# A change to a kernel

A Trainium2 kernel in Tile for eight cores. Each change is traced through the code before it is run; then its result is given, and at the end why.

## The inputs

From the reference program:

~~~python
D_MODEL = 2048
BATCH = 1
SEQ = 512
DEPTH = 1
CHUNK = 64
WINDOW = 128
WINDOW_CHUNKS = WINDOW // CHUNK
ROPE_THETA = 10000.0
EPS = 1e-6
Q_BLOCK = 128
MASK_VALUE = -1e30
A_HEADS = 16
A_KV_HEADS = 2
A_HEAD_DIM = 64
A_WIDTH = A_HEADS * A_HEAD_DIM
B_HEADS = 8
B_Q_LORA = 512
B_KV_LORA = 256
B_NOPE = 128
B_ROPE = 64
B_V = 128
B_WIDTH = B_HEADS * B_V
MIX_WIDTH = A_WIDTH + B_WIDTH
A_Q_COLS = A_WIDTH
A_K_COLS = A_KV_HEADS * A_HEAD_DIM
A_V_COLS = A_KV_HEADS * A_HEAD_DIM
A_G_COLS = A_WIDTH
B_CQ_COLS = B_Q_LORA
B_CKV_COLS = B_KV_LORA
B_KR_COLS = B_ROPE
B_G_COLS = B_WIDTH
IN_COLS = A_Q_COLS + A_K_COLS + A_V_COLS + A_G_COLS + B_CQ_COLS + B_CKV_COLS + B_KR_COLS + B_G_COLS
kernel_name = "hybrid_swa_sink_mla_gated_block"
_drawn_inputs = setup_float32
def setup_float32(seed: int = 0) -> dict:
    key = jax.random.key(0)
    ks = jax.random.split(key, 10)
    f32 = jnp.float32
    x = jax.random.normal(ks[0], (BATCH, SEQ, D_MODEL), f32)
    norm_in_w = 1.0 + 0.02 * jax.random.normal(ks[1], (D_MODEL,), f32)
    w_in = jax.random.normal(ks[2], (D_MODEL, IN_COLS), f32) * D_MODEL ** -0.5
    sinks_a = jax.random.normal(ks[3], (A_HEADS,), f32)
    q_a_norm_w = 1.0 + 0.02 * jax.random.normal(ks[4], (B_Q_LORA,), f32)
    w_q_b = jax.random.normal(ks[5], (B_Q_LORA, B_HEADS * (B_NOPE + B_ROPE)), f32) * B_Q_LORA ** -0.5
    kv_a_norm_w = 1.0 + 0.02 * jax.random.normal(ks[6], (B_KV_LORA,), f32)
    w_kv_b = jax.random.normal(ks[7], (B_KV_LORA, B_HEADS * (B_NOPE + B_V)), f32) * B_KV_LORA ** -0.5
    w_out = jax.random.normal(ks[8], (MIX_WIDTH, D_MODEL), f32) * MIX_WIDTH ** -0.5
    final_norm_w = 1.0 + 0.02 * jax.random.normal(ks[9], (D_MODEL,), f32)
    return {"x": x, "norm_in_w": norm_in_w, "w_in": w_in, "sinks_a": sinks_a,
            "q_a_norm_w": q_a_norm_w, "w_q_b": w_q_b, "kv_a_norm_w": kv_a_norm_w,
            "w_kv_b": w_kv_b, "w_out": w_out, "final_norm_w": final_norm_w}
def setup_float32(seed=0):
    import zlib
    import numpy as np
    out = dict(_drawn_inputs(seed))
    spreads = {}
    factors = {'norm_in_w': 8.0,
     'sinks_a': 8.0,
     'q_a_norm_w': 8.0,
     'kv_a_norm_w': 8.0,
     'final_norm_w': 2.786}
    for name, (base, spread) in spreads.items():
        noise = np.random.default_rng([zlib.crc32(name.encode()), seed]).standard_normal(out[name].shape)
        drawn = base * np.exp(spread * noise) if base else spread * noise
        out[name] = __import__('jax').numpy.asarray(drawn.astype(out[name].dtype))
    for name, factor in factors.items():
        out[name] = (out[name] * factor).astype(out[name].dtype)
    return out
def setup_inputs():
    return {k: jnp.asarray(v).astype(jnp.bfloat16) for k, v in setup_float32(0).items()}
~~~

## The kernel

This version passes the check below. Parts that the changes do not touch are left out, as marked.

~~~python
import numpy as np
import concourse.bass as bass
from concourse import mybir
from concourse.libnrt import PhysicalAddress
from concourse.replica_groups import get_dma_mask_from_physical, logical_to_physical_core_id
F32 = mybir.dt.float32
F16 = mybir.dt.float16
BF16 = mybir.dt.bfloat16
ALU = mybir.AluOpType
ACTF = mybir.ActivationFunctionType
AX = mybir.AxisListType
GROUPS = [list(range(8))]
EPS = 1e-6
S = 512
P = 128
ALL8 = ("core_a", "core_b", "hbm")
G4 = ("core_b", "hbm")
TILE_OF = {(0, 0): 0, (1, 0): 1, (1, 1): 2, (0, 1): 3}
SCHEDULE = """
selects stat1 lat_send0 diag1 rin_bc1 lat_sq0 lat_send1 lat_sq1 loads_a q_0 lsq_mm lsq_send loads_b exp_table
q_4 hn3 q_8 hk q_tab hn0 k_mm hn2 q_12 rq rk_dg vb_mm q_raw hn1 k_raw g2_0 vb_ev rk_mm q_cos q_rot k_rope
kn_mm rk_ev q_sin rqp q_bd g2_4 v_order kn_ev wqr_cp A0S A1S kr_mm A0M qr_mm kr_ev A1M va_mm A0X kr_rot g2_8
qr_ev kr_rope va_ev g2_12 loads_d A0N A1X qr_rot A0T qr_rope qn_mm kr_order1 g2_th A1N kr_order0 A0E g3_0
qn_ev g2_sil A0V B0S0 A0G B0S1 B1S1 B0M0 g3_4 B0M1 B0X0 B1M1 B0X1 A1T B1S0 A1E B0N0 g3_8 B0N1 B1X1 B1M0 B0T1
B0T0 B1N1 A1V B0E1 g3_12 B0E0 B1X0 A1G B1T1 B1N0 g3_th B0V0 B0V1 o1a B1E1 g3_sil B0G B1T0 o0a B1E0 sqrt_table
B1V0 B1V1 o2a B1G o0b o1b ys0 o2b ys1 o3a ys2 yr0 o3b yf0 yr1 ys3 yr2 yf1 yf2 yr3 yf3
"""
ON_POOL = ('hn1',)
ON_VECTOR = ('B0E0', 'B1E0', 'k_raw', 'qr_ev')
def input_shard_spec():
    return {
        "w_q_b": (None, G4),
        "w_kv_b": (None, G4),
        "w_out": (None, ALL8),
        "sinks_a": (G4,),
        "final_norm_w": (ALL8,),
    }
def _tables():
    pos = np.arange(S, dtype=np.float32)
    inv = (1.0 / (np.float32(10000.0) ** (np.arange(0, 64, 2, dtype=np.float32) / np.float32(64)))).astype(np.float32)
    ang = pos[:, None] * inv[None, :]
    cos = np.concatenate([np.cos(ang).T] * 4, 0)
    sin = np.concatenate([np.sin(ang).T] * 4, 0)
    rot = np.zeros((P, P), np.float32)
    for m in range(P):
        if m % 64 < 32:
            rot[m + 32, m] = -1.0
        else:
            rot[m - 32, m] = 1.0
    eye = np.eye(P, dtype=np.float32)
    small = np.concatenate([eye, 0.5 * eye, rot], 1)
    full = np.concatenate([cos, sin], 1)[0:32]
    mask = []
    for hf in range(2):
        toks = np.concatenate([np.arange(P) + P * hf, np.arange(P) + P * (3 - hf)])
        m = np.zeros((8, 3 * P), np.float32)
        for j in range(2):
            for q in range(P):
                m[toks[P * j + q] // 64, P * j + q] = 65504.0
        if hf == 0:
            m[0, 2 * P:] = 1.0
        mask.append(m)
    f = lambda a: np.ascontiguousarray(a).astype(np.float16)
    return f(small), f(full), f(np.concatenate(mask, 0))
def kernel(tc, ins, outs):
    with tc.sbuf_pool(name="sb", bufs=1) as sb, tc.psum_pool(name="ps", bufs=8) as pp, tc.manual_schedule():
        _body(tc, ins, outs, sb, pp)
def _body(tc, ins, outs, sb, pp):
    nc = tc.nc
    out = outs[0]
    x, w_in = ins["x"], ins["w_in"]
    names = ("small", "full", "mask")
    small_d, full_d, mask_d = [nc.inline_tensor(a, "tab_" + n) for a, n in zip(_tables(), names)]
    def bank(name):
        return pp.tile([P, 512], F32, name=name, tag="b")
    def st(shape, dt, name):
        return sb.tile(shape, dt, name=name)
    xs = st([P, 2, 2048], BF16, "xs")
    W = [st([P, 16, 256], BF16, f"w{i}") for i in range(4)]
    Wkr = st([P, 16, 64], BF16, "wkr")
    small = st([P, 3 * P], F16, "small")
    full32 = st([32, 1024], F16, "full32")
    full = st([P, 1024], F16, "full")
    maskL = st([8, 3 * P], F16, "maskL")
    nrm = st([16, P], BF16, "nrm")
    nrm2 = st([6, P], BF16, "nrm2")
    wqb = st([P, 4, 384], BF16, "wqb")
    wkvb = st([P, 2, 512], BF16, "wkvb")
    wout = st([P, 16, 256], BF16, "wout")
    xsl = st([P, 4, 256], BF16, "xsl")
    fwB = st([P, 256], BF16, "fwb")
    skb = st([P, 4], BF16, "skb")
    ident = small[:, 0:P]
    hident = small[:, P:2 * P]
    rotm = small[:, 2 * P:3 * P]
    ones16 = st([P, 256], F16, "ones16")
    nc.vector.memset(ones16[:], 1.0)
    nw = st([P, 24], F32, "nw")
    nc.vector.memset(nw[:], 1.0)
    act0 = st([P, 1], F32, "act0")
    nc.scalar.dma_start(out=small[:], in_=small_d[:, :])
    nc.scalar.activation(out=act0[:], in_=nw[:, 0:1], func=ACTF.Sqrt)
    nc.scalar.dma_start(out=nrm[:], in_=ins["norm_in_w"].rearrange("(k p) -> k p", p=P))
    nc.scalar.dma_start(out=full32[:], in_=full_d[:, :])
    r = nc.sync.partition_id()
    hf = nc.sync.snap(r // 4)
    g = nc.sync.snap(r % 4)
    tA = nc.sync.snap(hf * P)
    tB = nc.sync.snap(384 - hf * P)
    win_v = w_in.rearrange("(k p) c -> p k c", p=P)
    for j, off in enumerate((tA, tB)):
        for c in range(2):
            nc.sync.dma_start(out=xs[:, j, 1024 * c:1024 * c + 1024], in_=x[0, bass.ds(off, P), 1024 * c:1024 * c + 1024])
    lat_off = nc.sync.snap(g * 256 + 2304 - ((g + 1) // 4) * 2048, min_val=1024, max_val=2816)
    g256 = nc.sync.snap(g * 256)
    for c in range(4):
        nc.sync.dma_start(out=W[0][:, 4 * c:4 * c + 4, :], in_=win_v[:, 4 * c:4 * c + 4, bass.ds(lat_off, 256)])
    for c in range(2):
        nc.sync.dma_start(out=W[1][:, 8 * c:8 * c + 8, :], in_=win_v[:, 8 * c:8 * c + 8, bass.ds(g256, 256)])
    mhalf = st([P, 4], F32, "mhalf")
    nc.gpsimd.memset(mhalf[:], -0.5)
    pid_g = nc.gpsimd.partition_id()
    nc.gpsimd.dma_start(out=nrm2[0:4, :], in_=ins["q_a_norm_w"].rearrange("(k p) -> k p", p=P))
    nc.gpsimd.dma_start(out=nrm2[4:6, :], in_=ins["kv_a_norm_w"].rearrange("(k p) -> k p", p=P))
    nc.gpsimd.dma_start(out=maskL[:], in_=mask_d[bass.ds(nc.gpsimd.snap((pid_g // 4) * 8), 8), :])
    nc.gpsimd.dma_start(out=skb[:], in_=ins["sinks_a"][:].unsqueeze(0).broadcast_to([P, 4]))
    epsc = st([P, 1], F32, "epsc")
    nc.vector.memset(epsc[:], EPS)
    onesb = st([P, 1], BF16, "onesb")
    nc.vector.memset(onesb[:], 1.0)
    kbm = st([8, S], F32, "kbm")
    nc.vector.memset(kbm[:], -65504.0)
    qrM = [st([P, 256], F16, f"qrM{h}") for h in range(2)]
    kM = [st([P, S], F16, f"kM{h}") for h in range(2)]
    for h in range(2):
        other = slice(64 - 64 * h, P - 64 * h)
        nc.gpsimd.memset(qrM[h][other, :], 0.0)
        nc.gpsimd.memset(kM[h][other, :], 0.0)
    maskA = st([8, 64], BF16, "maskA")
    nc.vector.memset(maskA[:], -1e30)
    Qbd = st([P, 2, 4, P], F16, "Qbd")
    nc.vector.memset(Qbd[:], 0.0)
    ka = st([P, 64 + S], F16, "ka")
    kb = st([P, 64 + S], F16, "kb")
    kTw = [st([P, 192], F16, f"kTw{j}") for j in range(2)]
    nc.vector.memset(ka[:, 0:64], 0.0)
    nc.vector.memset(kb[:, 0:64], 0.0)
    vTp = st([P, 64 + S], F16, "vTp")
    nc.vector.memset(vTp[:, 0:64], 0.0)
    nc.gpsimd.affine_select(out=kM[1][0:8, :].rearrange("p (c k) -> p c k", k=64), in_=kbm[:].rearrange("p (c k) -> p c k", k=64),
                            pattern=[[1, 8], [0, 64]], compare_op=ALU.is_gt, fill=0.0, base=0, channel_multiplier=-1)
    nc.gpsimd.tensor_copy(out=kM[0][64:72, :], in_=kM[1][0:8, :])
    nc.gpsimd.tensor_copy(out=qrM[0][64:72, :], in_=maskL[:, 0:256])
    nc.gpsimd.tensor_copy(out=qrM[1][0:8, :], in_=maskL[:, 0:256])
    lat = st([P, 4, P], F16, "lat")
    latA = st([P, 8, 512], F16, "latA")
    lsq = st([P, 4], F32, "lsq")
    lsqA = st([P, 8, 4], F32, "lsqA")
    krs = st([P, 64], F16, "krs")
    krA = st([P, 8, 64], F16, "krA")
    mA = [st([P, 2, P], F16, f"mA{j}") for j in range(2)]
    mB = [st([P, 2, P], F16, f"mB{j}") for j in range(2)]
    mAA = [st([P, 8, 256], F16, f"mAA{j}") for j in range(2)]
    mBA = [st([P, 8, 256], F16, f"mBA{j}") for j in range(2)]
    yA = [st([P, 8, 258], BF16, f"yA{t}") for t in range(4)]
    with tc.collective(replica_groups=GROUPS, shared_outs=[latA[:, :, 0:256], latA[:, :, 256:512]] + [t[:] for t in [lsqA, krA] + mAA + mBA + yA], sems=20) as cc:
        sems = list(cc.sems)
        def bcast(dst, src):
            s = sems.pop(0)
            dst = dst if isinstance(dst, bass.AP) else dst[:]
            inc = cc.remote_dma_broadcast_einops(dst, src, remote_sem=s, repeat="R p f -> S p R f")
            cc.wait_inc(s, inc, acquire=[dst])
        def gather(dst):
            sem = sems.pop(0)
            read = {}
            for arm in tc.SwitchCoreId([mybir.EngineType.Pool], n=128):
                rank = arm.logical % 8
                chip = [logical_to_physical_core_id(arm.logical - rank + i) for i in range(8)]
                to = PhysicalAddress.from_phys(chip[0])
                masks = [get_dma_mask_from_physical(c, chip[0]) for c in chip]
                if rank == 0:
                    cc.wait_inc(sem, sum(m.bit_count() for m in masks[1:]), acquire=[dst[:, 1:8, :]])
                    continue
                n = masks[rank].bit_count()
                if n not in read:
                    read[n] = sems.pop(0)
                cc.remote_dma(dst[:, rank, :].bitcast(F32), dst[:, 0, :].bitcast(F32), remote_sem=sem, pid=to.pnc, routing_id=to.rid, dma_engine_mask=masks[rank], local_sem=read[n])
                cc.wait_inc(read[n], n, acquire_for_writing=[dst[:, 0, :]])
        pid = nc.partition_id()
        pids = [e.partition_id() for e in (nc.vector, nc.scalar, nc.sync)]
        hft = nc.tensor.snap(pid // 4)
        gt = nc.tensor.snap(pid % 4)
        gv = nc.vector.snap(pid % 4)
        woff = [nc.tensor.snap(hft * P), nc.tensor.snap(384 - hft * P)]
        woff2 = [nc.tensor.snap(hft * P + 64), nc.tensor.snap(448 - hft * P)]
        hfv = nc.vector.snap(pid // 4)
        wv = [nc.vector.snap(hfv * P), nc.vector.snap(384 - hfv * P)]
        warm = bank("warm")
        def keep_warm(n):
            for _ in range(n):
                nc.tensor.matmul(warm[:, 0:256], ones16[:, 0:P], ones16[:], start=True, stop=True)
        keep_warm(10)
        mine = st([P, 512], F16, "mine")
        rep = st([32, 4, 32], F16, "rep")
        nc.vector.tensor_copy(out=rep[:], in_=ident[0:32, 0:32].unsqueeze(1).broadcast_to([32, 4, 32]))
        def b2(ap):
            return ap.unsqueeze(1).broadcast_to([P, 2, 256])
# ... lines 208 to 216 left out
        def xsq(j, c, e):
            xv = xs[:, j, 512 * c:512 * c + 512]
            acc = ssq[:, j, c:c + 1]
            if e == "a":
                nc.scalar.activation(out=junk[e][:], in_=xv, func=ACTF.Square, accum_out=acc)
            else:
                nc.vector.scalar_tensor_tensor(out=junk[e][:], in0=xv, scalar=1.0, in1=xv, op0=ALU.mult, op1=ALU.mult, accum_out=acc)
        def xred(j):
            nc.vector.tensor_reduce(out=ms[:, j:j + 1], in_=ssq[:, j, :], axis=AX.X, op=ALU.add)
        def xsqrt(j):
            nc.scalar.activation(out=rin[:, j:j + 1], in_=ms[:, j:j + 1], func=ACTF.Sqrt, scale=1.0 / 2048, bias=epsc[:])
        def xdg(j):
            nc.vector.reciprocal(out=rin[:, j:j + 1], in_=rin[:, j:j + 1])
            nc.vector.tensor_scalar(out=dgx[:, j, :], in0=ident, scalar1=rin[:, j:j + 1], scalar2=None, op0=ALU.mult)
        tpx = {}
        def xtr(j, c2):
            for c in (2 * c2, 2 * c2 + 1):
                tpx[j, c] = tp = bank(f"tp{j}{c}")
                for k in range(4):
                    kt = 4 * c + k
                    nc.tensor.matmul(tp[:, P * k:P * k + P], xs[:, j, P * kt:P * kt + P], ident, start=True, stop=True)
        def xev(j, c, e):
            tp = tpx[j, c]
            if e == "v":
                nc.vector.tensor_tensor(out=hR[:, 4 * c:4 * c + 4, P * j:P * j + P], in0=tp[:].rearrange("p (k q) -> p k q", q=P),
                                        in1=nw[:, 4 * c:4 * c + 4].unsqueeze(2).broadcast_to([P, 4, P]), op=ALU.mult)
            else:
                for k in range(4):
                    kt = 4 * c + k
                    nc.scalar.mul(hR[:, kt, P * j:P * j + P], tp[:, P * k:P * k + P], nw[:, kt:kt + 1])
# ... lines 247 to 280 left out
        def latmm(j, c):
            for kt in range(4 * c, 4 * c + 4):
                for cb in range(2):
                    nc.tensor.matmul(lps[j][cb][:, 0:P], W[0][:, kt, P * cb:P * cb + P], hR[:, kt, P * j:P * j + P], start=kt == 0, stop=kt == 15)
        def rin_bc(j):
            js = slice(P * j, P * j + P)
            nc.tensor.matmul(rbp[:, js], ones16[:, 0:P], dgx[:, j, :], start=True, stop=True)
            nc.scalar.copy(out=rinB[:, js], in_=rbp[:, js])
# ... lines 289 to 302 left out
        T = {}
        steps = {}
        def step(f):
            steps[f.__name__] = f
            return f
        def nat(t):
            v = t.rearrange("p (t k) -> p t k", k=P)
            return v[:, 0:4:3, :], v[:, 1:3, :]
        def latk(gg, cb, f):
            return latA[:, 4 * f + gg, :].rearrange("p (j c t) -> p j c t", j=2, c=2)[:, :, cb, :]
        def ev(name, o, i):
            (nc.vector.tensor_copy if name in ON_VECTOR else nc.scalar.copy)(out=o, in_=i)
        sql = st([P, 2, 256], BF16, "sql")
        rk2 = st([P, 2], F32, "rk2")
        def lat_send(j):
            js = slice(P * j, P * j + P)
            for cb in range(2):
                nc.vector.scalar_tensor_tensor(out=lat[:, 2 * j + cb, :], in0=lps[j][cb][:, 0:P], scalar=lw[:, cb:cb + 1], in1=rinB[:, js], op0=ALU.mult, op1=ALU.mult)
            bcast(latA[:, :, 256 * j:256 * j + 256], lat[:, 2 * j:2 * j + 2, :].rearrange("p a b -> p (a b)"))
        def lat_sq(j):
            js = slice(P * j, P * j + P)
            for cb in range(2):
                nc.scalar.activation(out=sql[:, cb, js], in_=lps[j][cb][:, 0:P], func=ACTF.Square)
        for j in range(2):
            steps[f"lat_send{j}"] = lambda j=j: lat_send(j)
            steps[f"lat_sq{j}"] = lambda j=j: lat_sq(j)
        @step
        def stat1():
            xred(1)
            xsqrt(1)
        @step
        def diag1():
            xdg(1)
            nc.vector.tensor_tensor(out=rin2[:], in0=rin[:], in1=rin[:], op=ALU.mult)
        @step
        def rin_bc1():
            rin_bc(1)
        def normalise(c):
            kc = slice(4 * c, 4 * c + 4)
            if f"hn{c}" in ON_POOL:
                for k in range(4 * c, 4 * c + 4, 2):
                    nc.gpsimd.tensor_tensor(out=hT[:, k:k + 2, :], in0=hR[:, k:k + 2, :], in1=b2(rinB[:]), op=ALU.mult)
            else:
                nc.vector.tensor_tensor(out=hT[:, kc, :], in0=hR[:, kc, :], in1=rinB[:].unsqueeze(1).broadcast_to([P, 4, 256]), op=ALU.mult)
        for c in range(4):
            steps[f"hn{c}"] = lambda c=c: normalise(c)
        @step
        def lsq_mm():
            T["sps"] = sps = bank("sps")
            for j in range(2):
                for cb in range(2):
                    nc.tensor.matmul(sps[:, j:j + 1], sql[:, cb, P * j:P * j + P], onesb[:], start=cb == 0, stop=cb == 1)
        @step
        def lsq_send():
            sps = T["sps"]
            nc.vector.tensor_tensor(out=lsq[:, 0:2], in0=sps[:, 0:2], in1=rin2[:], op=ALU.mult)
            nc.scalar.activation(out=rk2[:], in_=lsq[:, 0:2], func=ACTF.Sqrt, scale=1.0 / 256, bias=epsc[:])
            nc.vector.reciprocal(out=lsq[:, 2:4], in_=rk2[:])
            bcast(lsqA, lsq[:])
        def wload(i, k0, k1, gate=None):
            base = {1: 0, 2: 1280, 3: 3136}[i]
            if gate is not None:
                nc.vector.tensor_copy(out=W[i][:, k0, 0:1], in_=gate)
            nc.sync.dma_start(out=W[i][:, k0:k1, :], in_=win_v[:, k0:k1, bass.ds(nc.sync.snap(g256 + base), 256)])
        @step
        def loads_a():
            nc.vector.tensor_copy(out=wkvb[:, 0, 0:1], in_=lat[:, 3, 0:1])
            nc.sync.dma_start(out=wkvb[:], in_=ins["w_kv_b"].rearrange("(k p) c -> p k c", p=P))
        @step
        def loads_b():
            wload(2, 0, 4, lsq[:, 2:3])
            for i in range(4):
                nc.sync.dma_start(out=full[32 * i:32 * i + 32, :], in_=full_d[:, :])
            wload(2, 4, 8)
            nc.sync.dma_start(out=Wkr[:], in_=win_v[:, :, 3072:3136])
            nc.sync.dma_start(out=wqb[:], in_=ins["w_q_b"].rearrange("(k p) c -> p k c", p=P))
            wload(2, 8, 16)
            wload(3, 0, 16)
        @step
        def loads_d():
            nc.vector.tensor_copy(out=xsl[0:64, 0, 0:1], in_=krs[0:64, 32:33])
            nc.sync.dma_start(out=xsl[:], in_=x[0].rearrange("(t p) c -> p t c", p=P)[:, :, bass.ds(nc.sync.snap(r * 256), 256)])
            nc.sync.dma_start(out=fwB[:], in_=ins["final_norm_w"][:].unsqueeze(0).broadcast_to([P, 256]))
            wout_v = ins["w_out"].rearrange("(k p) c -> p k c", p=P)
            for c in range(2):
                nc.sync.dma_start(out=wout[:, 8 * c:8 * c + 8, :], in_=wout_v[:, 8 * c:8 * c + 8, :])
        @step
        def exp_table():
            act1 = st([P, 1], F32, "act1")
            nc.scalar.activation(out=act1[:], in_=act0[:], func=ACTF.Exp)
        krw = st([64, 64], F16, "krw")
        kt1 = st([64, 64], F16, "kt1")
        kt2 = st([64, 64], F16, "kt2")
        g64 = nc.vector.snap(gv * 64)
        hK = st([P, 16, 64], F16, "hK")
        @step
        def hk():
            gp = nc.gpsimd.snap((pid % 4) * 64)
            for k in (0, 8):
                nc.gpsimd.tensor_tensor(out=hK[:, k:k + 8, :], in0=hR[:, k:k + 8, bass.ds(gp, 64)], in1=rinB[:, bass.ds(gp, 64)].unsqueeze(1).broadcast_to([P, 8, 64]), op=ALU.mult)
        @step
        def kr_mm():
            krp = bank("krp")
            for kt in range(16):
                nc.tensor.matmul(krp[0:64, 0:64], Wkr[:, kt, :], hK[:, kt, :], start=kt == 0, stop=kt == 15)
            T["krp"] = krp
        @step
        def kr_ev():
            ev("kr_ev", krw[:], T["krp"][0:64, 0:64])
        @step
        def kr_rot():
            T["krr"] = krr = bank("krr")
            nc.tensor.matmul(krr[0:64, 0:64], rotm[0:64, 0:64], krw[:], start=True, stop=True)
        @step
        def kr_rope():
            krr = T["krr"]
            nc.vector.tensor_tensor(out=kt1[:], in0=krw[:], in1=mine[0:64, 0:256][:, bass.ds(g64, 64)], op=ALU.mult)
            nc.vector.tensor_tensor(out=kt2[:], in0=krr[0:64, 0:64], in1=mine[0:64, 256:512][:, bass.ds(g64, 64)], op=ALU.mult)
            for h in range(2):
                nc.vector.tensor_tensor(out=krs[64 * h:64 * h + 64, :], in0=kt1[:], in1=kt2[:], op=ALU.add)
            bcast(krA, krs[:])
        def kr_order(h):
            pr = slice(64 * h, 64 * h + 64)
            v = kM[h][pr].rearrange("p (c k) -> p c k", k=64)
            nc.gpsimd.tensor_copy(out=v[:, 0:2, :], in_=krA[pr, 0:2, :])
            nc.gpsimd.tensor_copy(out=v[:, 2:6, :], in_=krA[pr, 4:8, :])
            nc.gpsimd.tensor_copy(out=v[:, 6:8, :], in_=krA[pr, 2:4, :])
        for h in range(2):
            steps[f"kr_order{h}"] = lambda h=h: kr_order(h)
        sel = st([P, 3, 2, 64], F16, "sel")
        sk4 = st([P, 2, 2], F32, "sk4")
        nsk4 = st([P, 2, 2], F32, "nsk4")
        def selm(i):
            return sel[:, i].rearrange("p a b -> p (a b)")
        @step
        def selects():
            kvo = nc.gpsimd.snap(((pid % 4) // 2) * 64)
            for i, (src, f) in enumerate(((ident, 0.125), (rotm, 0.125), (ident, 1.0))):
                for a in range(2):
                    nc.gpsimd.tensor_scalar(out=sel[:, i, a, :], in0=src[:, bass.ds(kvo, 64)], scalar1=f, scalar2=None, op0=ALU.mult)
            for h in range(2):
                pr = slice(64 * h, 64 * h + 64)
                sv = skb[pr, :].rearrange("p (a b) -> p b a", b=2)[:, h:h + 1, :].broadcast_to([64, 2, 2])
                nc.gpsimd.tensor_copy(out=sk4[pr], in_=sv)
                nc.gpsimd.tensor_scalar(out=nsk4[pr], in0=sv, scalar1=-1.0, scalar2=None, op0=ALU.mult)
        qraw = st([P, 2, 256], F16, "qraw")
        qt1 = st([P, 2, 256], F16, "qt1")
        qt2 = st([P, 2, 256], F16, "qt2")
        def qproj(k0):
            if k0 == 0:
                T["q"] = [bank("qps0"), bank("qps1")]
            for kt in range(k0, k0 + 4):
                for cb in range(2):
                    nc.tensor.matmul(T["q"][cb][:, 0:256], W[1][:, kt, P * cb:P * cb + P], hR[:, kt, :], start=kt == 0, stop=kt == 15)
        for k0 in range(0, 16, 4):
            steps[f"q_{k0}"] = lambda k0=k0: qproj(k0)
        mineR = st([P, 512], F16, "mineR")
        @step
        def q_tab():
            nc.vector.tensor_tensor(out=mineR[:].rearrange("p (a b) -> p a b", a=2), in0=mine[:].rearrange("p (a b) -> p a b", a=2), in1=b2(rinB[:]), op=ALU.mult)
        @step
        def q_raw():
            for cb in range(2):
                ev("q_raw", qraw[:, cb, :], T["q"][cb][:, 0:256])
        @step
        def q_cos():
            nc.vector.tensor_tensor(out=qt1[:], in0=qraw[:], in1=b2(mineR[:, 0:256]), op=ALU.mult)
        @step
        def q_rot():
            T["qrot"] = bank("qrot")
            nc.tensor.matmul(T["qrot"][:], rotm, qraw[:].rearrange("p a b -> p (a b)"), start=True, stop=True)
        @step
        def q_sin():
            nc.vector.tensor_tensor(out=qt2[:], in0=T["qrot"][:].rearrange("p (a b) -> p a b", a=2), in1=b2(mineR[:, 256:512]), op=ALU.mult)
        @step
        def q_bd():
            for h in range(2):
                pr = slice(64 * h, 64 * h + 64)
                nc.vector.tensor_tensor(out=Qbd[pr, :, :, 64 * h:64 * h + 64], in0=qt1[pr].rearrange("p a (c q) -> p a c q", q=64),
                                        in1=qt2[pr].rearrange("p a (c q) -> p a c q", q=64), op=ALU.add)
        k16 = st([P, 2, S], F16, "k16")
        VA = st([P, 4, P], F16, "VA")
        @step
        def v_order():
            for f in range(2):
                nc.gpsimd.tensor_copy(out=nat(vTp[:, 64:])[f], in_=latk(3, 1, f))
        @step
        def k_mm():
            T["k"] = [bank("kps"), bank("kps2")]
            for i in range(2):
                for f in range(2):
                    nc.tensor.matmul(nat(T["k"][i][:])[f], selm(i), latk(3, 0, f), start=True, stop=True)
        @step
        def k_raw():
            if "k_raw" in ON_VECTOR:
                nc.vector.tensor_tensor(out=ka[:, 64:], in0=T["k"][0][:], in1=full[:, 0:512], op=ALU.mult)
                nc.vector.tensor_tensor(out=kb[:, 64:], in0=T["k"][1][:], in1=full[:, 512:1024], op=ALU.mult)
                return
            for i in range(2):
                nc.scalar.copy(out=k16[:, i, :], in_=T["k"][i][:])
        @step
        def k_rope():
            if "k_raw" not in ON_VECTOR:
                nc.vector.tensor_tensor(out=ka[:, 64:], in0=k16[:, 0, :], in1=full[:, 0:512], op=ALU.mult)
                nc.vector.tensor_tensor(out=kb[:, 64:], in0=k16[:, 1, :], in1=full[:, 512:1024], op=ALU.mult)
            for j in range(2):
                nc.vector.tensor_tensor(out=kTw[j][:], in0=ka[:, bass.ds(wv[j], 192)], in1=kb[:, bass.ds(wv[j], 192)], op=ALU.add)
        @step
        def va_mm():
            T["va"] = vps = bank("vps")
            for j in range(2):
                for c in range(2):
                    nc.tensor.matmul(vps[:, P * (2 * j + c):P * (2 * j + c) + P], vTp[:, bass.ds((woff, woff2)[c][j], P)], selm(2), start=True, stop=True)
        @step
        def va_ev():
            ev("va_ev", VA[:], T["va"][:].rearrange("p (a b) -> p a b", a=4))
        rk = st([P, 4], F32, "rk")
# ... lines 520 to 523 left out
        @step
        def rk_dg():
            nc.vector.tensor_copy(out=rk[:, 0:4:3], in_=lsqA[:, 2, 2:4])
            nc.vector.tensor_copy(out=rk[:, 1:3], in_=lsqA[:, 6, 2:4])
            for t in range(4):
                nc.vector.tensor_scalar(out=dgk[:, t, :], in0=ident, scalar1=rk[:, t:t + 1], scalar2=None, op0=ALU.mult)
        @step
        def rk_mm():
            T["rk"] = bank("rkp")
            nc.tensor.matmul(T["rk"][:], ones16[:, 0:P], dgk[:].rearrange("p t k -> p (t k)"), start=True, stop=True)
        @step
        def rk_ev():
            ev("rk_ev", rkB[:], T["rk"][:])
        @step
        def rq():
            hf4 = nc.vector.snap(hfv * 4)
            nc.vector.tensor_copy(out=sq2[:], in_=lsqA[:, bass.ds(hf4, 2), 0:2])
            nc.vector.tensor_tensor(out=rqs[:], in0=sq2[:, 0, :], in1=sq2[:, 1, :], op=ALU.add)
            nc.vector.tensor_scalar(out=rqs[:], in0=rqs[:], scalar1=192.0 / 512, scalar2=192.0 * EPS, op0=ALU.mult, op1=ALU.add)
        @step
        def rqp():
            nc.gpsimd.tensor_tensor(out=rqs[:], in0=rqs[:], in1=mhalf[:, 0:2], op=ALU.pow)
        wkv_v = wkvb[:].rearrange("p k (h c) -> p k h c", h=2)
        wq_v = wqb[:].rearrange("p k (h c) -> p k h c", h=2)
        kn = st([P, 2, S], F16, "kn")
        VB = st([P, 4, 256], F16, "VB")
# ... lines 550 to 555 left out
        def cq(k):
            v = latA[:, bass.ds(slots[k // 2], 1), :].rearrange("p o (j c t) -> p (o j) c t", j=2, c=2)
            return v[:, :, k % 2, :]
        @step
        def kn_mm():
            T["kn"] = [bank("knp0"), bank("knp1")]
            for h in range(2):
                for f in range(2):
                    for k in range(2):
                        nc.tensor.matmul(nat(T["kn"][h][:])[f], wkvb[:, k, 256 * h:256 * h + P], latk(2, k, f), start=k == 0, stop=k == 1)
        @step
        def kn_ev():
            for h in range(2):
                nc.vector.tensor_tensor(out=kn[:, h, :], in0=T["kn"][h][:], in1=rkB[:], op=ALU.mult)
        @step
        def vb_mm():
            T["vb"] = [bank("vbp0"), bank("vbp1")]
            for f in range(2):
                for j in range(2):
                    for k in range(2):
                        nc.tensor.matmul(T["vb"][f][:, 256 * j:256 * j + 256], latk(2, k, f)[:, j, :], wkv_v[:, k, :, P:256], start=k == 0, stop=k == 1)
        @step
        def vb_ev():
            for f in range(2):
                for j in range(2):
                    t = TILE_OF[(f, j)]
                    v = T["vb"][f][:, 256 * j:256 * j + 256]
                    if "vb_ev" in ON_VECTOR:
                        nc.vector.tensor_scalar(out=VB[:, t, :], in0=v, scalar1=rk[:, t:t + 1], scalar2=None, op0=ALU.mult)
                    else:
                        nc.scalar.mul(VB[:, t, :], v, rk[:, t:t + 1])
        @step
        def wqr_cp():
            nc.gpsimd.tensor_copy(out=wqr[:].rearrange("p k (h c) -> p k h c", h=2), in_=wq_v[:, :, :, P:192])
        @step
        def qr_mm():
            T["qr"] = bank("qrp")
            for k in range(4):
                nc.tensor.matmul(T["qr"][:, 0:256], wqr[:, k, :], cq(k), start=k == 0, stop=k == 3)
        @step
        def qn_mm():
            T["qn"] = bank("qnp")
            for h in range(2):
                for k in range(4):
                    nc.tensor.matmul(T["qn"][:, 256 * h:256 * h + 256], wq_v[:, k, h, 0:P], cq(k), start=k == 0, stop=k == 3)
        @step
        def qr_ev():
            ev("qr_ev", qrw[:], T["qr"][:, 0:256])
        @step
        def qn_ev():
            ev("qn_ev", qn[:], T["qn"][:].rearrange("p (a b) -> p a b", a=2))
        @step
        def qr_rot():
            T["qrr"] = bank("qrr")
            nc.tensor.matmul(T["qrr"][:, 0:256], rotm, qrw[:], start=True, stop=True)
        @step
        def qr_rope():
            nc.vector.tensor_tensor(out=r1[:], in0=qrw[:], in1=mine[:, 0:256], op=ALU.mult)
            nc.vector.tensor_tensor(out=r2[:], in0=T["qrr"][:, 0:256], in1=mine[:, 256:512], op=ALU.mult)
            for h in range(2):
                pr = slice(64 * h, 64 * h + 64)
                nc.vector.tensor_tensor(out=qrM[h][pr, :], in0=r1[pr, :], in1=r2[pr, :], op=ALU.add)
        gps = {}
        th = {i: st([P, 2, 256], F16, f"th{i}") for i in (2, 3)}
        sil = {i: st([P, 2, 256], F16, f"sil{i}") for i in (2, 3)}
        def gate_mm(i, k0):
            if k0 == 0:
                gps[i] = [bank(f"gp{i}0"), bank(f"gp{i}1")]
            for kt in range(k0, k0 + 4):
                for cb in range(2):
                    nc.tensor.matmul(gps[i][cb][:, 0:256], W[i][:, kt, P * cb:P * cb + P], hT[:, kt, :], start=kt == 0, stop=kt == 15)
        def gate_th(i):
            for cb in range(2):
                nc.scalar.activation(out=th[i][:, cb, :], in_=gps[i][cb][:, 0:256], func=ACTF.Tanh, scale=0.5)
        def gate_sil(i):
            for cb in range(2):
                nc.vector.scalar_tensor_tensor(out=sil[i][:, cb, :], in0=th[i][:, cb, :], scalar=1.0, in1=gps[i][cb][:, 0:256], op0=ALU.add, op1=ALU.mult)
        for i in (2, 3):
            for k0 in (0, 4, 8, 12):
                steps[f"g{i}_{k0}"] = lambda i=i, k0=k0: gate_mm(i, k0)
            steps[f"g{i}_th"] = lambda i=i: gate_th(i)
            steps[f"g{i}_sil"] = lambda i=i: gate_sil(i)
        def attn_a(j):
            nm, l, es = [st([P, 4], F32, f"{n}A{j}") for n in ("nm", "l", "es")]
            lh = st([P, 4], F16, f"lhA{j}")
            pa, dg, pt = [st([P, 4, P], F16, f"{n}A{j}") for n in ("pa", "dg", "pt")]
            b = {}
            def S_():
                b["s"] = sp = bank(f"sA{j}")
                for c in range(2):
                    for hp in range(2):
                        u = 2 * c + hp
                        o = sp[:, P * u:P * u + P]
                        m = j == 0 and c == 0
                        nc.tensor.matmul(o, Qbd[:, hp, 2 * j + c, :], kTw[j][:, 64 * c:64 * c + P], start=True, stop=not m)
                        if m:
                            nc.tensor.matmul(o[:, 0:64], maskL[:, 2 * P:3 * P], maskA[:], start=False, stop=True)
            def M():
                nc.vector.tensor_reduce(out=nm[:], in_=b["s"][:].rearrange("p (c k) -> p c k", k=P), axis=AX.X, op=ALU.max, negate=True)
                nc.vector.tensor_tensor(out=nm[:], in0=nm[:], in1=nsk4[:].rearrange("p a b -> p (a b)"), op=ALU.min)
                nc.gpsimd.tensor_tensor(out=es[:], in0=nm[:], in1=sk4[:].rearrange("p a b -> p (a b)"), op=ALU.add)
            def X():
                for u in range(4):
                    nc.scalar.activation(out=pa[:, u, :], in_=b["s"][:, P * u:P * u + P], func=ACTF.Exp, bias=nm[:, u:u + 1], accum_out=l[:, u:u + 1])
                nc.scalar.activation(out=es[:], in_=es[:], func=ACTF.Exp)
            def N():
                nc.vector.tensor_tensor(out=l[:], in0=l[:], in1=es[:], op=ALU.add)
                with nc.allow_low_precision("normaliser of a 16-bit product"):
                    nc.vector.reciprocal(out=lh[:], in_=l[:])
                nc.vector.tensor_tensor(out=dg[:], in0=hident.unsqueeze(1).broadcast_to([P, 4, P]), in1=lh[:].unsqueeze(2).broadcast_to([P, 4, P]), op=ALU.mult)
            def T_():
                b["t"] = bank(f"ptA{j}")
                for u in range(4):
                    nc.tensor.matmul(b["t"][:, P * u:P * u + P], pa[:, u, :], dg[:, u, :], start=True, stop=True)
            def E():
                ev(f"A{j}E", pt[:], b["t"][:].rearrange("p (c k) -> p c k", k=P))
            def V():
                b["o"] = bank(f"oA{j}")
                for c in range(2):
                    nc.tensor.matmul(b["o"][:, 256 * c:256 * c + 256], VA[:, 2 * j + c, :], pt[:, 2 * c:2 * c + 2, :].rearrange("p a b -> p (a b)"), start=True, stop=True)
            def G():
                for h in range(2):
                    pr = slice(64 * h, 64 * h + 64)
                    nc.vector.tensor_tensor(
                        out=mA[j][pr].rearrange("p a (c q) -> p c a q", c=2),
                        in0=b["o"][pr].rearrange("p (c a k) -> p c a k", c=2, a=2)[:, :, :, 64 * h:64 * h + 64],
                        in1=sil[2][pr, :, P * j:P * j + P].rearrange("p a (c q) -> p c a q", c=2), op=ALU.mult)
                bcast(mAA[j], mA[j][:].rearrange("p a b -> p (a b)"))
            for n, f in (("S", S_), ("M", M), ("X", X), ("N", N), ("T", T_), ("E", E), ("V", V), ("G", G)):
                steps[f"A{j}{n}"] = f
        def attn_b(j):
            n = 256 * (j + 1)
# ... lines 688 to 693 left out
            def S_(h):
                b["s", h] = bank(f"sB{j}{h}")
                o = b["s", h][:, 0:n]
                nc.tensor.matmul(o, qn[:, h, qs], kn[:, h, 0:n], start=True, stop=False)
                nc.tensor.matmul(o, qrM[h][:, qs], kM[h][:, 0:n], start=False, stop=True)
            def M(h):
                nc.vector.tensor_reduce(out=nm[:, h:h + 1], in_=b["s", h][:, 0:n], axis=AX.X, op=ALU.max, negate=True)
                nc.vector.tensor_scalar(out=nm[:, h:h + 1], in0=nm[:, h:h + 1], scalar1=rqs[:, j:j + 1], scalar2=None, op0=ALU.mult)
            def X(h):
                nc.scalar.activation(out=pb[:, h, :], in_=b["s", h][:, 0:n], func=ACTF.Exp, bias=nm[:, h:h + 1], scale=rqs[:, j:j + 1], accum_out=l[:, h:h + 1])
            def N(h):
                nc.vector.reciprocal(out=l[:, h:h + 1], in_=l[:, h:h + 1])
                nc.vector.tensor_scalar(out=dg[:, h, :], in0=hident, scalar1=l[:, h:h + 1], scalar2=None, op0=ALU.mult)
            def T_(h):
                b["t", h] = bank(f"ptB{j}{h}")
                for k in range(nb):
                    nc.tensor.matmul(b["t", h][:, P * k:P * k + P], pb[:, h, P * k:P * k + P], dg[:, h, :], start=True, stop=True)
            def E(h):
                ev(f"B{j}E{h}", pt[:, h, :], b["t", h][:, 0:n])
            def V(h):
                if "o" not in b:
                    b["o"] = bank(f"oB{j}")
                for k in range(nb):
                    nc.tensor.matmul(b["o"][:, P * h:P * h + P], VB[:, k, P * h:P * h + P], pt[:, h, P * k:P * k + P], start=k == 0, stop=k == nb - 1)
            def G():
                nc.vector.tensor_tensor(out=mB[j][:], in0=b["o"][:, 0:256].rearrange("p (h q) -> p h q", h=2), in1=sil[3][:, :, qs], op=ALU.mult)
                bcast(mBA[j], mB[j][:].rearrange("p a b -> p (a b)"))
            for n_, f in (("S", S_), ("M", M), ("X", X), ("N", N), ("T", T_), ("E", E), ("V", V)):
                for h in range(2):
                    steps[f"B{j}{n_}{h}"] = lambda f=f, h=h: f(h)
            steps[f"B{j}G"] = G
        for j in range(2):
            attn_a(j)
            attn_b(j)
        @step
        def sqrt_table():
            act2 = st([P, 1], F32, "act2")
            nc.scalar.activation(out=act2[:], in_=epsc[:], func=ACTF.Sqrt)
        yp = {}
        def omm(t, half):
            f, j = {v: k for k, v in TILE_OF.items()}[t]
            if half == 0:
                yp[t] = bank(f"y{t}")
                nc.tensor.matmul(yp[t][:, 0:256], ident, xsl[:, t, :], start=True, stop=False)
            m = (mAA, mBA)[half][j]
            for gg in range(4):
                for a in range(2):
                    i = 8 * half + 2 * gg + a
                    nc.tensor.matmul(yp[t][:, 0:256], m[:, 4 * f + gg, P * a:P * a + P], wout[:, i, :], start=False, stop=i == 15)
        def ysend(t):
            jk = st([P, 256], BF16, f"jk{t}")
            nc.scalar.activation(out=jk[:], in_=yp[t][:, 0:256], func=ACTF.Square, accum_out=yA[t][:, 0, 256:258].bitcast(F32))
            nc.vector.tensor_tensor(out=yA[t][:, 0, 0:256], in0=yp[t][:, 0:256], in1=fwB[:], op=ALU.mult)
            gather(yA[t])
        def yfin(t):
            rs = st([P, 2], F32, f"rs{t}")
            sj = st([P, 8], F32, f"sj{t}")
            of = st([P, 8, 256], BF16, f"of{t}")
            with tc.If(pids[1] == 0):
                nc.scalar.activation(out=sj[:], in_=yA[t][:, :, 256:258].bitcast(F32).rearrange("p r o -> p (r o)"), func=ACTF.Copy, accum_out=rs[:, 0:1])
                nc.scalar.activation(out=rs[:, 1:2], in_=rs[:, 0:1], func=ACTF.Sqrt, scale=1.0 / 2048, bias=epsc[:])
            T["rs", t], T["of", t] = rs, of
        def yscale(t):
            rs, of = T["rs", t], T["of", t]
            parts = [slice(0, 8)] if sum(n.startswith("yf") for n in steps) > 0 else [slice(0, 4), slice(4, 8)]
            with tc.If(pids[0] == 0):
                nc.vector.reciprocal(out=rs[:, 1:2], in_=rs[:, 1:2])
                for c in parts:
                    nc.vector.tensor_scalar(out=of[:, c, :], in0=yA[t][:, c, 0:256], scalar1=rs[:, 1:2], scalar2=None, op0=ALU.mult)
            with tc.If(pids[2] == 0):
                for c in parts:
                    nc.sync.dma_start(out=out[0, P * t:P * t + P, 256 * c.start:256 * c.stop], in_=of[:, c, :].rearrange("p r c -> p (r c)"))
        for t in range(4):
            for half in range(2):
                steps[f"o{t}{'ab'[half]}"] = lambda t=t, half=half: omm(t, half)
            steps[f"ys{t}"] = lambda t=t: ysend(t)
            steps[f"yr{t}"] = lambda t=t: yfin(t)
            steps[f"yf{t}"] = lambda t=t: yscale(t)
        for n in SCHEDULE.split():
            steps.pop(n)()
        assert not steps, list(steps)
~~~

## The check

Each version is built for the chip and then run in the instruction-level simulator with its race detector on. The run must end, and the outputs must be finite and agree with the reference within bounds. A version can fail by a data race, a semaphore race, a deadlock, NaN or inf, wrong values, a read of memory that it has not written, or a refusal by the build. The simulator fills memory that was never written with NaN and refuses most reads of bytes that still belong to an earlier tile. Tile gives a tile its slot at its first write; tiles of one tag take their slots in the order in which the code first writes them, while other ready work may be reordered; a deadlock over slots is found when the kernel is built.

## Change 1, to the kernel above

~~~diff
--- before.py
+++ after.py
@@ -18,15 +18,16 @@
 TILE_OF = {(0, 0): 0, (1, 0): 1, (1, 1): 2, (0, 1): 3}
 SCHEDULE = """
 selects stat1 lat_send0 diag1 rin_bc1 lat_sq0 lat_send1 lat_sq1 loads_a q_0 lsq_mm lsq_send loads_b exp_table
-q_4 hn3 q_8 hk q_tab hn0 k_mm hn2 q_12 rq rk_dg vb_mm q_raw hn1 k_raw g2_0 vb_ev rk_mm q_cos q_rot k_rope
-kn_mm rk_ev q_sin rqp q_bd g2_4 v_order kn_ev wqr_cp A0S A1S kr_mm A0M qr_mm kr_ev A1M va_mm A0X kr_rot g2_8
-qr_ev kr_rope va_ev g2_12 loads_d A0N A1X qr_rot A0T qr_rope qn_mm kr_order1 g2_th A1N kr_order0 A0E g3_0
-qn_ev g2_sil A0V B0S0 A0G B0S1 B1S1 B0M0 g3_4 B0M1 B0X0 B1M1 B0X1 A1T B1S0 A1E B0N0 g3_8 B0N1 B1X1 B1M0 B0T1
-B0T0 B1N1 A1V B0E1 g3_12 B0E0 B1X0 A1G B1T1 B1N0 g3_th B0V0 B0V1 o1a B1E1 g3_sil B0G B1T0 o0a B1E0 sqrt_table
-B1V0 B1V1 o2a B1G o0b o1b ys0 o2b ys1 o3a ys2 yr0 o3b yf0 yr1 ys3 yr2 yf1 yf2 yr3 yf3
+q_4 q_tab q_8 hk hn0 hn2 k_mm hn3 q_12 k_raw rq rk_dg kn_mm q_raw hn1 q_cos q_rot rk_mm q_sin vb_mm rk_ev q_bd
+kr_mm vb_ev k_rope g2_0 v_order wqr_cp kn_ev kr_ev A0S rqp kr_rot qn_mm kr_rope A0M qr_mm g2_4 qr_ev loads_d
+qn_ev A0X kr_order1 qr_rot g2_8 qr_rope kr_order0 A1S A0N B0S1 B0S0 A1M A0T B1S1 B0M1 A1X B1S0 B0M0 g2_12 A0E
+B0X0 B1M0 va_mm g2_th g3_0 A1N va_ev B1X0 B0N0 g3_4 g2_sil B0X1 B1M1 A0V g3_8 A0G B1X1 g3_12 B0N1 B1N0 B1N1
+B0T1 B0T0 g3_th A1T B0E1 B1T1 B0E0 A1E B1T0 g3_sil B0V0 B1E1 B0V1 A1V B1E0 o0a B0G A1G sqrt_table B1V0 B1V1
+o1a B1G o0b o1b ya0 ys0 yq0 o3a ya1 ys1 yq1 o3b o2a ya3 yr0 ys3 yq3 yf0 o2b yr1 ya2 yf1 yq2 ys2 yr3 yf3 yr2
+yf2
 """
 ON_POOL = ('hn1',)
-ON_VECTOR = ('B0E0', 'B1E0', 'k_raw', 'qr_ev')
+ON_VECTOR = ('A0E', 'B0E0', 'B0E1', 'qn_ev')
 def input_shard_spec():
     return {
         "w_q_b": (None, G4),
@@ -53,15 +54,13 @@
     mask = []
     for hf in range(2):
         toks = np.concatenate([np.arange(P) + P * hf, np.arange(P) + P * (3 - hf)])
-        m = np.zeros((8, 3 * P), np.float32)
+        m = np.zeros((8, 2 * P), np.float32)
         for j in range(2):
             for q in range(P):
                 m[toks[P * j + q] // 64, P * j + q] = 65504.0
-        if hf == 0:
-            m[0, 2 * P:] = 1.0
         mask.append(m)
     f = lambda a: np.ascontiguousarray(a).astype(np.float16)
-    return f(small), f(full), f(np.concatenate(mask, 0))
+    return f(small), f(full), f(np.concatenate(mask, 0)), np.array([[-1e30], [0.0]], np.float32)
 def kernel(tc, ins, outs):
     with tc.sbuf_pool(name="sb", bufs=1) as sb, tc.psum_pool(name="ps", bufs=8) as pp, tc.manual_schedule():
         _body(tc, ins, outs, sb, pp)
@@ -69,8 +68,8 @@
     nc = tc.nc
     out = outs[0]
     x, w_in = ins["x"], ins["w_in"]
-    names = ("small", "full", "mask")
-    small_d, full_d, mask_d = [nc.inline_tensor(a, "tab_" + n) for a, n in zip(_tables(), names)]
+    names = ("small", "full", "mask", "pad")
+    small_d, full_d, mask_d, pad_d = [nc.inline_tensor(a, "tab_" + n) for a, n in zip(_tables(), names)]
     def bank(name):
         return pp.tile([P, 512], F32, name=name, tag="b")
     def st(shape, dt, name):
@@ -81,7 +80,8 @@
     small = st([P, 3 * P], F16, "small")
     full32 = st([32, 1024], F16, "full32")
     full = st([P, 1024], F16, "full")
-    maskL = st([8, 3 * P], F16, "maskL")
+    maskL = st([8, 2 * P], F16, "maskL")
+    padA = st([P, 1], F32, "padA")
     nrm = st([16, P], BF16, "nrm")
     nrm2 = st([6, P], BF16, "nrm2")
     wqb = st([P, 4, 384], BF16, "wqb")
@@ -123,6 +123,7 @@
     nc.gpsimd.dma_start(out=nrm2[0:4, :], in_=ins["q_a_norm_w"].rearrange("(k p) -> k p", p=P))
     nc.gpsimd.dma_start(out=nrm2[4:6, :], in_=ins["kv_a_norm_w"].rearrange("(k p) -> k p", p=P))
     nc.gpsimd.dma_start(out=maskL[:], in_=mask_d[bass.ds(nc.gpsimd.snap((pid_g // 4) * 8), 8), :])
+    nc.gpsimd.dma_start(out=padA[:], in_=pad_d[bass.ds(nc.gpsimd.snap(pid_g // 4), 1), :].broadcast_to([P, 1]))
     nc.gpsimd.dma_start(out=skb[:], in_=ins["sinks_a"][:].unsqueeze(0).broadcast_to([P, 4]))
     epsc = st([P, 1], F32, "epsc")
     nc.vector.memset(epsc[:], EPS)
@@ -136,8 +137,6 @@
         other = slice(64 - 64 * h, P - 64 * h)
         nc.gpsimd.memset(qrM[h][other, :], 0.0)
         nc.gpsimd.memset(kM[h][other, :], 0.0)
-    maskA = st([8, 64], BF16, "maskA")
-    nc.vector.memset(maskA[:], -1e30)
     Qbd = st([P, 2, 4, P], F16, "Qbd")
     nc.vector.memset(Qbd[:], 0.0)
     ka = st([P, 64 + S], F16, "ka")
@@ -150,8 +149,8 @@
     nc.gpsimd.affine_select(out=kM[1][0:8, :].rearrange("p (c k) -> p c k", k=64), in_=kbm[:].rearrange("p (c k) -> p c k", k=64),
                             pattern=[[1, 8], [0, 64]], compare_op=ALU.is_gt, fill=0.0, base=0, channel_multiplier=-1)
     nc.gpsimd.tensor_copy(out=kM[0][64:72, :], in_=kM[1][0:8, :])
-    nc.gpsimd.tensor_copy(out=qrM[0][64:72, :], in_=maskL[:, 0:256])
-    nc.gpsimd.tensor_copy(out=qrM[1][0:8, :], in_=maskL[:, 0:256])
+    nc.gpsimd.tensor_copy(out=qrM[0][64:72, :], in_=maskL[:])
+    nc.gpsimd.tensor_copy(out=qrM[1][0:8, :], in_=maskL[:])
     lat = st([P, 4, P], F16, "lat")
     latA = st([P, 8, 512], F16, "latA")
     lsq = st([P, 4], F32, "lsq")
@@ -359,10 +358,8 @@
             nc.scalar.activation(out=rk2[:], in_=lsq[:, 0:2], func=ACTF.Sqrt, scale=1.0 / 256, bias=epsc[:])
             nc.vector.reciprocal(out=lsq[:, 2:4], in_=rk2[:])
             bcast(lsqA, lsq[:])
-        def wload(i, k0, k1, gate=None):
+        def wload(i, k0, k1):
             base = {1: 0, 2: 1280, 3: 3136}[i]
-            if gate is not None:
-                nc.vector.tensor_copy(out=W[i][:, k0, 0:1], in_=gate)
             nc.sync.dma_start(out=W[i][:, k0:k1, :], in_=win_v[:, k0:k1, bass.ds(nc.sync.snap(g256 + base), 256)])
         @step
         def loads_a():
@@ -370,17 +367,19 @@
             nc.sync.dma_start(out=wkvb[:], in_=ins["w_kv_b"].rearrange("(k p) c -> p k c", p=P))
         @step
         def loads_b():
-            wload(2, 0, 4, lsq[:, 2:3])
+            nc.vector.tensor_copy(out=Wkr[:, 0, 0:1], in_=lsq[:, 2:3])
+            nc.sync.dma_start(out=Wkr[:], in_=win_v[:, :, 3072:3136])
+            wload(2, 0, 4)
             for i in range(4):
                 nc.sync.dma_start(out=full[32 * i:32 * i + 32, :], in_=full_d[:, :])
+            nc.sync.dma_start(out=wqb[:], in_=ins["w_q_b"].rearrange("(k p) c -> p k c", p=P))
             wload(2, 4, 8)
-            nc.sync.dma_start(out=Wkr[:], in_=win_v[:, :, 3072:3136])
-            nc.sync.dma_start(out=wqb[:], in_=ins["w_q_b"].rearrange("(k p) c -> p k c", p=P))
             wload(2, 8, 16)
-            wload(3, 0, 16)
         @step
         def loads_d():
-            nc.vector.tensor_copy(out=xsl[0:64, 0, 0:1], in_=krs[0:64, 32:33])
+            nc.vector.tensor_copy(out=W[3][0:64, 0, 0:1], in_=krs[0:64, 32:33])
+            wload(3, 0, 8)
+            wload(3, 8, 16)
             nc.sync.dma_start(out=xsl[:], in_=x[0].rearrange("(t p) c -> p t c", p=P)[:, :, bass.ds(nc.sync.snap(r * 256), 256)])
             nc.sync.dma_start(out=fwB[:], in_=ins["final_norm_w"][:].unsqueeze(0).broadcast_to([P, 256]))
             wout_v = ins["w_out"].rearrange("(k p) c -> p k c", p=P)
@@ -646,11 +645,11 @@
                     for hp in range(2):
                         u = 2 * c + hp
                         o = sp[:, P * u:P * u + P]
-                        m = j == 0 and c == 0
-                        nc.tensor.matmul(o, Qbd[:, hp, 2 * j + c, :], kTw[j][:, 64 * c:64 * c + P], start=True, stop=not m)
-                        if m:
-                            nc.tensor.matmul(o[:, 0:64], maskL[:, 2 * P:3 * P], maskA[:], start=False, stop=True)
+                        nc.tensor.matmul(o, Qbd[:, hp, 2 * j + c, :], kTw[j][:, 64 * c:64 * c + P], start=True, stop=True)
             def M():
+                if j == 0:
+                    pad = b["s"][:].rearrange("p (c k) -> p c k", k=P)[:, 0:2, 0:64]
+                    nc.vector.tensor_scalar(out=pad, in0=pad, scalar1=padA[:], scalar2=None, op0=ALU.add)
                 nc.vector.tensor_reduce(out=nm[:], in_=b["s"][:].rearrange("p (c k) -> p c k", k=P), axis=AX.X, op=ALU.max, negate=True)
                 nc.vector.tensor_tensor(out=nm[:], in0=nm[:], in1=nsk4[:].rearrange("p a b -> p (a b)"), op=ALU.min)
                 nc.gpsimd.tensor_tensor(out=es[:], in0=nm[:], in1=sk4[:].rearrange("p a b -> p (a b)"), op=ALU.add)
@@ -734,16 +733,19 @@
             f, j = {v: k for k, v in TILE_OF.items()}[t]
             if half == 0:
                 yp[t] = bank(f"y{t}")
-                nc.tensor.matmul(yp[t][:, 0:256], ident, xsl[:, t, :], start=True, stop=False)
             m = (mAA, mBA)[half][j]
             for gg in range(4):
                 for a in range(2):
                     i = 8 * half + 2 * gg + a
-                    nc.tensor.matmul(yp[t][:, 0:256], m[:, 4 * f + gg, P * a:P * a + P], wout[:, i, :], start=False, stop=i == 15)
+                    nc.tensor.matmul(yp[t][:, 0:256], m[:, 4 * f + gg, P * a:P * a + P], wout[:, i, :], start=i == 0, stop=i == 15)
+        def yadd(t):
+            T["y", t] = st([P, 256], F32, f"yt{t}")
+            nc.vector.tensor_tensor(out=T["y", t][:], in0=yp[t][:, 0:256], in1=xsl[:, t, :], op=ALU.add)
+        def ysquare(t):
+            jk = st([P, 256], BF16, f"jk{t}")
+            nc.scalar.activation(out=jk[:], in_=T["y", t][:], func=ACTF.Square, accum_out=yA[t][:, 0, 256:258].bitcast(F32))
         def ysend(t):
-            jk = st([P, 256], BF16, f"jk{t}")
-            nc.scalar.activation(out=jk[:], in_=yp[t][:, 0:256], func=ACTF.Square, accum_out=yA[t][:, 0, 256:258].bitcast(F32))
-            nc.vector.tensor_tensor(out=yA[t][:, 0, 0:256], in0=yp[t][:, 0:256], in1=fwB[:], op=ALU.mult)
+            nc.vector.tensor_tensor(out=yA[t][:, 0, 0:256], in0=T["y", t][:], in1=fwB[:], op=ALU.mult)
             gather(yA[t])
         def yfin(t):
             rs = st([P, 2], F32, f"rs{t}")
@@ -766,6 +768,8 @@
         for t in range(4):
             for half in range(2):
                 steps[f"o{t}{'ab'[half]}"] = lambda t=t, half=half: omm(t, half)
+            steps[f"ya{t}"] = lambda t=t: yadd(t)
+            steps[f"yq{t}"] = lambda t=t: ysquare(t)
             steps[f"ys{t}"] = lambda t=t: ysend(t)
             steps[f"yr{t}"] = lambda t=t: yfin(t)
             steps[f"yf{t}"] = lambda t=t: yscale(t)
~~~

### Trace

**Step 1. The hunks, in order.**
- `SCHEDULE`: new step order, with new names `ya*` and `yq*`. Touches the order of first writes of PSUM tag "b".
- `ON_VECTOR`: `A0E`, `B0E1`, `qn_ev` go to VectorE; `k_raw` and `qr_ev` go to ScalarE.
- `_tables`: mask is 8 x 256 per half; a fourth table, F32 [2, 1].
- `maskL` is [8, 256]; `padA` is F32 [128, 1], loaded on the Pool queue; `maskA` is gone.
- `qrM` copies read `maskL[:]`.
- `wload` loses its gate; `loads_b` gates `Wkr`; `loads_d` gates `W[3]` and loads it in two halves.
- `S_` of `attn_a` drops the mask matmul; `M` adds `padA` in PSUM.
- `omm` drops the identity matmul; `yadd` and `ysquare` are new; `ysend` loses its square.

**Step 2. The pad mask.** Does the vector add hit the elements the matmul hit? The removed code wrote `o[:, 0:64]` for c = 0, hp = 0 and 1, so u = 0, 1: bank columns 0:64 and 128:192. The new view `[:, 0:2, 0:64]` of "(c k)" with k = 128 gives the same columns. Row `pid_g // 4` of `[[-1e30], [0.0]]` gives -1e30 for half 0 and 0 for half 1, matching the old `m[0, 2 * P:] = 1.0` for hf 0. The operand is one fp32 PSUM tensor, written back as fp32, with an SBUF [P, 1] scalar. The PSUM page of the Trainium skill lets VectorE write 4-byte dtypes there and take one tensor input from PSUM. Each matmul now has `stop=True`, so no group is open. `A0M` follows `A0S` and precedes `A0X`. The line `scalar1=padA[:]` closes it.

**Step 3. Mask shapes.** `mask_d` is [16, 256]; the slice `ds(8 * half, 8)` is [8, 256] into `maskL` [8, 256]. The destinations `qrM[0][64:72, :]` and `qrM[1][0:8, :]` are [8, 256]. No read of columns 256:384 remains. Consistent.

**Step 4. Loads.** Is each weight written before its reader? `Wkr` in `loads_b` precedes `kr_mm`; `wqb` precedes `wqr_cp` and `qn_mm`; `full` precedes `k_rope`. `W[3]` loads in `loads_d`, which comes after `kr_rope` (writer of `krs`) and before `g3_0`. The two halves 0:8 and 8:16 cover all 16. `xsl` is now only read by `yadd`, and `fwB` by `ysend`, both after `loads_d`. All written first.

**Step 5. Evictions.** With `k_raw` off VectorE, ScalarE fills `k16`, and `k_rope` takes the branch that writes `ka` and `kb` from it, so both branches are complete. `qn_ev`, `A0E` and `B0E1` become `tensor_copy` from PSUM to SBUF; `qr_ev` becomes a ScalarE copy. Legal operands.

**Step 6. Step dependencies up to the output.** `hn0 hn2 hn3 hn1` precede `g2_0`; `hk` precedes `kr_mm`; `rk_mm`, `rk_ev` precede `kn_ev`; `wqr_cp` precedes `qr_mm`. `qr_ev`, `qr_rot`, `qr_rope` and both `kr_order` steps precede `B0S1`. `rqp` precedes `B0M1`. `va_ev` precedes `A0V`; `g2_sil` precedes `A0G`; `g3_sil` precedes `B0G`. Each B unit runs S, M, X, N, T, E, V. `A0G` precedes `o0a`, `A1G` precedes `o3a`, and `B1G` precedes `o3b` and `o2b`. These hold.

**Step 7. PSUM slots.** Is there a point with a ninth live bank? Early: `qps0/1`, `kps/kps2` are freed by `q_raw` and `k_raw`. Around `vb_mm`: `knp0/1`, `rkp`, `vbp0/1` make 5. Middle, from `A1S`: gp20, gp21, sA1, sB01, sB00, ptA0, sB11 make 7. `A1X` frees one, and `B1S0` returns it to 7. `A0E` and `B0X0` leave 5, `va_mm` makes 6, and `g3_0` makes 8: gp20, gp21, sB01, sB11, sB10, vps, gp30, gp31. That is exactly `bufs=8`, and every release counted lies earlier in code order. Late: ptB01, ptB00, ptA1, ptB11 plus gp30/31 make 6. The bank `warm` belongs to partly unseen code (left-out lines may call `keep_warm`), but its printed use is before the schedule. No slot cycle shows.

**Step 8. `omm`.** `start=i == 0` is true once per tile, at half 0, gg 0, a 0; `stop` at i = 15. Each y tile has its own bank, so `o1a` between `o0a` and `o0b` does not clear the bits of tile 0. `yadd` reads after half b: `o0b o1b ya0`, `o2b yr1 ya2`. The sum with `xsl` in F32 replaces the identity matmul. Values agree.

**Step 9. Who fills columns 256:258 of `yA[t]` before the gather?** Previously `ysend` ran the `Square` with `accum_out=yA[t][:, 0, 256:258].bitcast(F32)` first and called `gather(yA[t])` last. Now that accumulator lives in `ysquare`, step `yq{t}`, while `gather` stays in `ysend`, step `ys{t}`. Steps run in the order of `for n in SCHEDULE.split(): steps.pop(n)()`. The string reads:
- t = 0: `ya0 ys0 yq0`
- t = 1: `ya1 ys1 yq1`
- t = 3: `ya3 yr0 ys3 yq3`
- t = 2: `ya2 yf1 yq2 ys2`

Only t = 2 has the square before the send.

Trip t = 0 on rank 1: `ys0` writes `yA[0][:, 0, 0:256]`, then issues `cc.remote_dma(dst[:, rank, :].bitcast(F32), dst[:, 0, :].bitcast(F32), ...)`. The source is 258 BF16 columns, or 129 F32 words; word 128 is columns 256:258. Does another line write that word earlier? `yA` comes from `st` with its own name, with no memset printed; `yadd` writes `yt0`; `ysquare(0)` has not been traced. The `Square` comes after the send in code order, and `acquire_for_writing=[dst[:, 0, :]]` makes it wait until the send has finished reading. So the wait orders the write after the read and cannot repair it: word 128 is read unwritten on all 128 partitions.

**Step 10. Could it be harmless?** On rank 0, `gather` only waits, so its own slot 0 gets the square through `yq0` before `yr0`. But slots 1 to 7 carry the seven senders' word 128. `yfin` copies `yA[t][:, :, 256:258]` with an accumulator into `rs[:, 0:1]`, so those words enter the mean square of every row. NaN there would reach `rs` and the output. The fault is therefore real on every schedule, because it is fixed in code order, not timing.

**Step 11. Other items.** Semaphores: eight `bcast` uses plus four gathers and their `read` semaphores, unchanged. Space: `yt0..3` add 4 KiB, while `maskL` and `maskA` shrink; the total cannot be formed from the printed lines.

**Step 12. Weighing.** Steps 2 to 8 close. Step 9 does not: the sends of tiles 0, 1 and 3 would read two BF16 columns of `yA` that nothing has written. The first event is that read on a sending core at `ys0`, before any NaN arithmetic on rank 0, so the forecast is a read of never-written memory, with NaN as its downstream form if the read itself is let through.

Verdict before the run: it reads memory that it has not written, or goes out of bounds (chance of passing: 4 in 100).

### Result

The version read memory that it had not written, or went out of bounds.

~~~text
concourse.bass_interp.WorkerFailure: Worker process crashed during simulation: 2 (exit code 1), 4 (exit code 1), 5 (exit code 1), 6 (exit code 1), 7 (exit code 1), 8 (exit code 1)
Worker 2 raised RuntimeError: Attempt to read data for sbuf tensor yA0_193 (id: 56) accessed memory that's partially uninitialized
(The other workers' errors are in this exception's `raised`, and on stderr.)
~~~

## Trying a fix

Step 9 found this fault. The message's `yA0` is its t = 0 tile, which `ys0` sends before `yq0` writes columns 256:258. Tiles 1 and 3 have the same slip. The repair must put each `yq` before its `ys`, which keeps the new split and needs no filler value.

~~~diff
--- before.py
+++ after.py
@@ -24,5 +24,5 @@
 B0X0 B1M0 va_mm g2_th g3_0 A1N va_ev B1X0 B0N0 g3_4 g2_sil B0X1 B1M1 A0V g3_8 A0G B1X1 g3_12 B0N1 B1N0 B1N1
 B0T1 B0T0 g3_th A1T B0E1 B1T1 B0E0 A1E B1T0 g3_sil B0V0 B1E1 B0V1 A1V B1E0 o0a B0G A1G sqrt_table B1V0 B1V1
-o1a B1G o0b o1b ya0 ys0 yq0 o3a ya1 ys1 yq1 o3b o2a ya3 yr0 ys3 yq3 yf0 o2b yr1 ya2 yf1 yq2 ys2 yr3 yf3 yr2
+o1a B1G o0b o1b ya0 yq0 ys0 o3a ya1 yq1 ys1 o3b o2a ya3 yr0 yq3 ys3 yf0 o2b yr1 ya2 yf1 yq2 ys2 yr3 yf3 yr2
 yf2
 """
~~~

All 258 columns of slot 0 are now written before each `gather`, on all four tiles. The swap adds no tile, semaphore or PSUM first write, and gathers still run in the order 0, 1, 3, 2. The new square needs only `yt`, which `ya` has written. The remaining risk is a second fault that the crash at tile 0 hid, such as a value or semaphore error later in the tail. That risk looks small. Chance of passing: 90 in 100.

The patched version passed the check.

The run confirms that the order in `SCHEDULE` was the whole fault in the simulator; the patched version was not run on a chip. It cures the fault: both writes of slot 0 precede each send. It keeps the split and gives up only the order `ys`, `yq` on tiles 0, 1 and 3. The try's "must" is too strong: a `gather` issued after both steps of its tile, for example in a step of its own, would also do. No run tested another hunk alone.

## Why change 1 failed

A remote send reads its source at its place in program order, so only writes issued before it can feed it; `acquire_for_writing` orders later writes alone. Before the change `ysend` did the square, the product and the `gather` in one step, so no order string could part them. A chip would be harmed: a stale word from each peer would enter the mean square on rank 0 and give wrong outputs (not run).

The trace in hindsight. The forecast was right, and step 9 decided it.

Step 7 is false in "ptB01, ptB00, ptA1, ptB11 plus gp30/31 make 6". `B0E1` stands before `B1T1`, so ptB01 is released first and the peak there is 5. Its other totals recount correctly; its remark on `warm` leans on left-out lines. Step 1 omits that `B1E0` also leaves `ON_VECTOR`.

The patched version's pass settles in the simulator the doubts on the pad add, loads and evictions, and its build those on PSUM slots and SBUF space. It shows no second fault behind the first. Worker 3's absence from the message is unexplained.

To carry over. When one step that wrote a whole buffer and sent it is split into two scheduled steps, check in the actual order string that every column of the sent slice is written before the send, in an earlier step or earlier in the step that issues it, tile by tile.
